# Moving the direct full-precision sub-products of the Strassen-style matmuls from the first-half input-projection groups to the two cross-attention score groups

A Trainium2 kernel in Tile, reviewed for correctness before it was run.

## The reference

~~~python
import math
import jax, jax.numpy as jnp
from jax import lax
import numpy as np
D_MODEL = 1024
BATCH = 1
SEQ = 2048
DEPTH = 1
MEM_LEN = 256
ATT_WIDTH = D_MODEL // 2
HEAD_DIM = 64
N_ATT_HEADS = ATT_WIDTH // HEAD_DIM
CONV_WIDTH = D_MODEL - ATT_WIDTH
CONV_K = 3
DILATED_PATTERNS = ((128, 1), (512, 4), (2048, 16))
N_MEM_HEADS = 4
MEM_HEAD_DIM = D_MODEL // N_MEM_HEADS
D_FF = 4 * D_MODEL
NORM_EPS = 1e-6
NEG_INF = -1e30
IN_COLS = 3 * ATT_WIDTH + 3 * CONV_WIDTH
kernel_name = "hybrid_dilated_attn_shortconv_block"
def rms_norm(x, g):
    xf = x.astype(jnp.float32)
    y = xf * lax.rsqrt(jnp.mean(xf * xf, axis=-1, keepdims=True) + NORM_EPS)
    return (y * g.astype(jnp.float32)).astype(x.dtype)
def dilated_window_attention(q, k, v, window, dilation):
    b, s, h, e = q.shape
    steps = window // dilation
    span = steps * dilation
    s_pad = -(-s // span) * span
    nb = s_pad // span
    pad = ((0, 0), (0, s_pad - s), (0, 0), (0, 0))
    def blocks(t):
        return jnp.pad(t, pad).reshape(b, nb, steps, dilation, h, e)
    def with_prev(t):
        prev = jnp.pad(t, ((0, 0), (1, 0), (0, 0), (0, 0), (0, 0), (0, 0)))[:, :-1]
        return jnp.concatenate([prev, t], axis=2)
    qb = blocks(q)
    kk = with_prev(blocks(k))
    vv = with_prev(blocks(v))
    scale = 1.0 / math.sqrt(e)
    scores = jnp.einsum('bnqrhe,bnkrhe->bnrhqk', qb, kk).astype(jnp.float32) * scale
    i = jnp.arange(steps)[:, None]
    j = jnp.arange(2 * steps)[None, :]
    band = (j >= i) & (j <= i + steps)
    has_prev = (jnp.arange(nb) > 0)[:, None, None]
    valid = band[None] & (has_prev | (j[None] >= steps))
    scores = jnp.where(valid[None, :, None, None], scores, NEG_INF)
    lse = jax.nn.logsumexp(scores, axis=-1)
    p = jnp.exp(scores - lse[..., None]).astype(v.dtype)
    o = jnp.einsum('bnrhqk,bnkrhe->bnqrhe', p, vv)
    o = o.reshape(b, s_pad, h, e)[:, :s]
    lse = jnp.transpose(lse, (0, 1, 4, 2, 3)).reshape(b, s_pad, h)[:, :s]
    return o, lse
def short_gated_conv(bg, cg, xc, conv_w):
    u = cg * xc
    up = jnp.pad(u, ((0, 0), (CONV_K - 1, 0), (0, 0)))
    s = u.shape[1]
    conv = sum(up[:, tap:tap + s] * conv_w[tap] for tap in range(CONV_K))
    return bg * conv
def hybrid_mixer(h, w_in, conv_w, g_attn_out, g_conv_out, w_out):
    b, s, _ = h.shape
    proj = h @ w_in
    q, k, v, bg, cg, xc = jnp.split(proj, 6, axis=-1)
    q = q.reshape(b, s, N_ATT_HEADS, HEAD_DIM)
    k = k.reshape(b, s, N_ATT_HEADS, HEAD_DIM)
    v = v.reshape(b, s, N_ATT_HEADS, HEAD_DIM)
    outs, lses = [], []
    for window, dilation in DILATED_PATTERNS:
        o, lse = dilated_window_attention(q, k, v, window, dilation)
        outs.append(o)
        lses.append(lse)
    mix_w = jax.nn.softmax(jnp.stack(lses, axis=0), axis=0)
    attn = jnp.einsum('pbsh,pbshe->bshe', mix_w, jnp.stack(outs, axis=0).astype(jnp.float32))
    attn = attn.astype(h.dtype).reshape(b, s, ATT_WIDTH)
    conv = short_gated_conv(bg, cg, xc, conv_w)
    merged = jnp.concatenate([rms_norm(attn, g_attn_out), rms_norm(conv, g_conv_out)], axis=-1)
    return merged @ w_out
def memory_cross_attention(h, mem_n, w_q_mem, w_kv_mem, w_o_mem):
    b, s, _ = h.shape
    q = (h @ w_q_mem).reshape(b, s, N_MEM_HEADS, MEM_HEAD_DIM)
    kv = mem_n @ w_kv_mem
    k, v = jnp.split(kv, 2, axis=-1)
    k = k.reshape(b, MEM_LEN, N_MEM_HEADS, MEM_HEAD_DIM)
    v = v.reshape(b, MEM_LEN, N_MEM_HEADS, MEM_HEAD_DIM)
    scores = jnp.einsum('bshe,bmhe->bhsm', q, k).astype(jnp.float32) / math.sqrt(MEM_HEAD_DIM)
    p = jax.nn.softmax(scores, axis=-1).astype(v.dtype)
    o = jnp.einsum('bhsm,bmhe->bshe', p, v).reshape(b, s, D_MODEL)
    return o @ w_o_mem
def squared_relu_mlp(h, w_up, w_down):
    a = jax.nn.relu(h @ w_up)
    return (a * a) @ w_down
def setup_inputs(seed: int = 0) -> dict:
    key = jax.random.key(seed)
    ks = jax.random.split(key, 17)
    f32 = jnp.float32
    def dense(k, fan_in, shape, gain=1.0):
        return jax.random.normal(k, shape, f32) * (gain * fan_in ** -0.5)
    def gain(k, n):
        return 1.0 + 0.02 * jax.random.normal(k, (n,), f32)
    return {
        "x": jax.random.normal(ks[0], (BATCH, SEQ, D_MODEL), f32),
        "mem": jax.random.normal(ks[1], (BATCH, MEM_LEN, D_MODEL), f32),
        "g_mix": gain(ks[2], D_MODEL),
        "w_in": dense(ks[3], D_MODEL, (D_MODEL, IN_COLS)),
        "conv_w": dense(ks[4], CONV_K, (CONV_K, CONV_WIDTH)),
        "g_attn_out": gain(ks[5], ATT_WIDTH),
        "g_conv_out": gain(ks[6], CONV_WIDTH),
        "w_out": dense(ks[7], D_MODEL, (D_MODEL, D_MODEL), 0.5),
        "g_xattn": gain(ks[8], D_MODEL),
        "g_mem": gain(ks[9], D_MODEL),
        "w_q_mem": dense(ks[10], D_MODEL, (D_MODEL, D_MODEL)),
        "w_kv_mem": dense(ks[11], D_MODEL, (D_MODEL, 2 * D_MODEL)),
        "w_o_mem": dense(ks[12], D_MODEL, (D_MODEL, D_MODEL), 0.5),
        "g_mlp": gain(ks[13], D_MODEL),
        "w_up": dense(ks[14], D_MODEL, (D_MODEL, D_FF)),
        "w_down": dense(ks[15], D_FF, (D_FF, D_MODEL), 0.5),
        "g_final": gain(ks[16], D_MODEL),
    }
def reference(x, mem, g_mix, w_in, conv_w, g_attn_out, g_conv_out, w_out,
              g_xattn, g_mem, w_q_mem, w_kv_mem, w_o_mem,
              g_mlp, w_up, w_down, g_final):
    for _ in range(DEPTH):
        x = x + hybrid_mixer(rms_norm(x, g_mix), w_in, conv_w, g_attn_out, g_conv_out, w_out)
        x = x + memory_cross_attention(rms_norm(x, g_xattn), rms_norm(mem, g_mem),
                                       w_q_mem, w_kv_mem, w_o_mem)
        x = x + squared_relu_mlp(rms_norm(x, g_mlp), w_up, w_down)
    return rms_norm(x, g_final)
_drawn_inputs = setup_inputs
def setup_inputs(seed=0):
    import zlib
    import numpy as np
    out = dict(_drawn_inputs(seed))
    spreads = {}
    factors = {'g_mix': 3.424,
     'g_attn_out': 8.0,
     'g_conv_out': 8.0,
     'g_xattn': 8.0,
     'g_mem': 8.0,
     'g_mlp': 4.941,
     'g_final': 2.866}
    for name, (base, spread) in spreads.items():
        noise = np.random.default_rng([zlib.crc32(name.encode()), seed]).standard_normal(out[name].shape)
        drawn = base * np.exp(spread * noise) if base else spread * noise
        out[name] = __import__('jax').numpy.asarray(drawn.astype(out[name].dtype))
    for name, factor in factors.items():
        out[name] = (out[name] * factor).astype(out[name].dtype)
    return out
~~~

## The kernel before

This version passed the check below.

Parts that the change does not touch are left out, as marked.

~~~python
import concourse.bass as bass
from concourse import mybir
F32 = mybir.dt.float32
F32R = mybir.dt.float32r
AF = mybir.ActivationFunctionType
OP = mybir.AluOpType
AX = mybir.AxisListType
PSUM = bass.MemoryType.PSUM
T, D, FF, J = 2048, 1024, 4096, 256
KC = D // 128
NTB = T // 512
HT = 1024
EPS = 1e-6
NEG = -1e30
NPAGE, NW, NS = 20, 6, 10
def f(ap):
    return ap.bitcast(F32)
class Later:
    def __init__(self):
        self.t, self.n, self.todo = 0, 0, []
    def at(self, d, fn, *args):
        self.todo.append((self.t + d, self.n, fn, args))
        self.n += 1
    def tick(self):
        self.t += 1
        due = sorted(x for x in self.todo if x[0] <= self.t)
        self.todo = [x for x in self.todo if x[0] > self.t]
        for _, _, fn, args in due:
            fn(*args)
    def flush(self):
        while self.todo:
            self.tick()
def body(tc, a, out):
    with tc.manual_schedule():
        _body(tc, a, out)
def _body(tc, a, out):
    nc = tc.nc
    pe, dve, act, pool, sp = nc.tensor, nc.vector, nc.scalar, nc.gpsimd, nc.sync
    cp = tc.alloc_tile_pool(name="const", bufs=1)
    dp = tc.alloc_tile_pool(name="dram", bufs=1, space=bass.MemoryType.DRAM)
    mp = tc.alloc_tile_pool(name="main", bufs=1)
    pp = tc.alloc_tile_pool(name="psum", bufs=1, space=PSUM)
    lt = Later()
    later, tick = lt.at, lt.tick
    def page(shape, dt=F32):
        return mp.tile(shape, dt, name="pg", tag="pg", bufs=NPAGE)
    def w4(shape, dt=F32):
        return mp.tile(shape, dt, name="w4", tag="w4", bufs=NW)
    def s2(shape, dt=F32):
        return mp.tile(shape, dt, name="s2", tag="s2", bufs=NS)
    def bank(shape=(128, 512)):
        return pp.tile(list(shape), F32, name="ps", tag="ps", bufs=8)
    def const(name, shape):
        t = cp.tile(shape, F32, name=name)
        sp.dma_start(t, a[name])
        return t
    vd = dp.tile([3, T, 512], F32, name="vd")
    qkd = dp.tile([4, 4, 128, T], F32, name="qkd")
    bgd = dp.tile([NTB, 128, 4, 512], F32, name="bgd")
    ud = dp.tile([2, 128, 4, 512], F32, name="ud")
    cvd = dp.tile([4, 128, T], F32, name="cvd")
    atd = dp.tile([4, 128, T], F32, name="atd")
    x1d = dp.tile([KC, 128, T], F32, name="x1d")
    aqd = dp.tile([2, 2, 128, 4, 512], F32, name="aqd")
    wbd = dp.tile([2, 2, 128, 4, 512], F32, name="wbd")
    ptd = dp.tile([2, 2, 2, 128, 4, 512], F32, name="ptd")
    x2d = dp.tile([KC, 128, T], F32, name="x2d")
    memd = dp.tile([128, KC, J], F32, name="memd")
    mzd = dp.tile([4, 2, 3, 2, T], F32, name="mzd")
    btd = dp.tile([4, 3, 2, T], F32, name="btd")
    def split(hi, lo, src, eng=None):
        act.activation(hi, src, AF.Copy)
        (eng or dve).tensor_tensor(lo, src, f(hi), OP.subtract)
    def mm3(ps, items):
        n = len(items)
        for i, (wh, wl, xh, xl) in enumerate(items):
            pe.matmul(ps, wh, xh, start=i == 0, stop=False)
            pe.matmul(ps, wh, xl, start=False, stop=False)
            pe.matmul(ps, wl, xh, start=False, stop=i == n - 1)
    def rsqrt(dst, src, n, width):
        tmp = cp.tile([128, 32], F32, name="tmp", bufs=2)
        ms, s, r, t = (tmp[:, i * n:(i + 1) * n] for i in range(4))
        dve.tensor_scalar(ms, src, 1.0 / width, EPS, OP.mult, OP.add)
        act.activation(s, ms, AF.Sqrt)
        dve.reciprocal(r, s)
        dve.tensor_tensor(t, r, r, OP.mult)
        dve.tensor_tensor(t, t, ms, OP.mult)
        dve.tensor_scalar(t, t, -0.5, 1.5, OP.mult, OP.add)
        dve.tensor_tensor(dst, r, t, OP.mult)
    def rows(acc, to=None):
        n = acc.shape[1] // 128
        if to is None:
            to = cp.tile([128, 4], F32, name="rsum", bufs=3)[:, :n]
        tp = bank()[:, :n * 128]
        for j in range(n):
            pe.transpose(tp[:, j * 128:j * 128 + 128], acc[:, j * 128:j * 128 + 128], ident)
        dve.tensor_reduce(to, tp.rearrange("p (j c) -> p j c", c=128), op=OP.add, axis=AX.X)
        return to
    def rows_pe(acc):
        st = bank()
        n = acc.shape[1] // 128
        for j in range(n):
            pe.matmul(st[:, j:j + 1], acc[:, j * 128:j * 128 + 128], ones, start=True, stop=True)
        return st[:, :n]
    def bcast(r):
        rb = bank()
        n = r.shape[1]
        for j in range(n):
            pe.transpose(rb[:, j * 128:j * 128 + 128], r[:, j:j + 1].to_broadcast([128, 128]), ident)
        return rb[:, :n * 128]
    def rvec():
        return cp.tile([128, 8], F32, name="rvec", bufs=4)
    def addsq(acc, c, eng=None):
        if acc is None:
            acc = s2([128, c.shape[1]])
            act.activation(acc, c, AF.Square)
            return acc
        sq = s2([128, c.shape[1]])
        act.activation(sq, c, AF.Square)
        (eng or pool).tensor_tensor(acc, acc, sq, OP.add)
        return acc
    class Weights:
        def __init__(self, srcs, deep):
            self.srcs, self.deep, self.raw, self.hl = srcs, deep, {}, {}
        def load(self, i):
            if i >= len(self.srcs) or i in self.raw:
                return
            i -= i % 2
            t = page([128, 2, KC, 128])
            for j in range(2):
                self.raw[i + j] = t[:, j]
                sp.dma_start(t[:, j], self.srcs[i + j].rearrange("p (k c) -> p k c", k=KC))
        def split(self, i):
            if i < len(self.srcs) and i not in self.hl:
                self.load(i)
                self.hl[i] = w4([128, KC, 128], F32R), w4([128, KC, 128], F32R)
                for j, e in enumerate((dve if i else pool, pool)):
                    split(*(t_[:, 4 * j:4 * j + 4] for t_ in (*self.hl[i], self.raw[i])), e)
        def get(self, i):
            for d in range(2 + self.deep):
                self.split(i + d)
            for d in range(2, 7):
                self.load(i + d)
            return self.hl[i]
    order = (1, 2, 6, 7, 4, 5, 3)
    QUAD = [(0, 0), (0, 1), (1, 0), (1, 1)]
    DST = {1: (0, 0), 2: (0, 0), 6: (0, 1), 7: (1, 1), 4: (1, 0), 5: (1, 1), 3: (0, 1)}
    DONE = (2, 4, 5, 3)
    KIND = dict(enumerate(["vg", "ux", "qk"] * 2 + [None] * 2 + ["w", "w", "s", "s", "o", "o"] + ["up", "down"] * 8, -2))
    NS_ = len(KIND) - 2
    KEEP = {g: kd in ("ux", "qk", "up") or g == 1 for g, kd in KIND.items()}
    BQ = {g: {} for g in KIND}
    WQ, WP, OP_, S2_, TS, C = {}, {}, {}, {}, {}, {}
    LOOK = 4
    WHOLE = {(g, p) for g in range(-2, 12) if KIND[g] and (g in (-1,0)) for p in ((4, 5) if g == -2 else (2, 4))}
    bk, pss, OUT = {}, {}, {}
    WSUM = ({3: (-2, -1, 4, 5), 2: (-2, -1, 4, 5), 1: (14, 15, 16, 17), 4: (18, 19, 20, 21)},
            {3: (-2, -1, 2, 4), 2: (-2, 0, 3, 5), 1: (10, 13, 14, 17), 4: (18, 19, 20, 21)})
    OSUM = ({3: (0, 1, 2, 3), 2: (0, 1, 2, 3), 4: (6, 7, 8, 9), 1: (10, 11, 12, 13)},
            {3: (7, 7, 8, 8), 4: (11, 11, 12, 12), 1: (15, 15, 16, 16)})
    def w_load(g, i, j):
        WQ[g, i, j] = t_ = page([128, 4, 512])
        kd = KIND[g]
        if kd == "s":
            for m in range(4):
                t0 = g % 2 * HT + i * 512 + m * 128
                sp.dma_start(t_[:, m].rearrange("p (k c) -> p k c", k=4),
                             x1d[4 * j:4 * j + 4, :, t0:t0 + 128].rearrange("k p c -> p k c"))
        elif kd == "o":
            sp.dma_start(t_, wbd[i, j])
        else:
            src, r = {"vg": ("w_in", 0), "ux": ("w_in", 8), "qk": ("w_in", 16), "w": ("w_out", 0)}.get(kd, ("w_" + kd, (g - 12) // 2 % 4 * 8))
            if kd == "w":
                j = 1 - j
            sp.dma_start(t_, a[src][r + 4 * i:r + 4 * i + 4, :, j * 512:j * 512 + 512].rearrange("m p c -> p m c"))
    def w_src(g, p, m):
        return S2_[m] if p in (6, 3) else WQ[g, *{1: (0, 0), 2: (0, 1), 7: (0, 0), 4: (1, 1), 5: (1, 0)}[p]][:, m]
    def w_hi(n):
        g, r = divmod(n, 28)
        p, m = order[r // 4], r % 4
        if (g, p) in WHOLE:
            return
        src = w_src(g, p, m)
        if KIND[g] == "vg" and m > 1:
            WP[n] = t_ = page([128, 2, 4, 256], F32R) if m == 2 else WP[n - 1]
            hi, lo = (t_[:, l, :, m % 2 * 128:m % 2 * 128 + 128] for l in range(2))
            src = src.rearrange("p (k c) -> p k c", k=4)
        else:
            WP[n] = t_ = w4([128, 2, 4, 128], F32R)
            hi, lo = (t_[:, l].rearrange("p k c -> p (k c)") for l in range(2))
        act.activation(hi, src, AF.Copy)
        WP["lo", n] = lo, src, hi
    def w_lo(n, eng):
        if (n // 28, order[n % 28 // 4]) in WHOLE:
            return
        lo, src, hi = WP.pop(("lo", n))
        eng.tensor_tensor(lo, src, f(hi), OP.subtract)
    def w_sum(g, i, m):
        a11, a12, a21, a22 = (WQ[g, i_, j][:, m] for i_, j in QUAD)
        eng = pool if g == 6 and m > 1 else dve
        if i == 3:
            eng.tensor_tensor(a11, a11, a21, OP.subtract)
        if i == 2:
            S2_[m] = s2([128, 512])
            eng.tensor_tensor(S2_[m], a22, a11, OP.subtract)
        if i == 1:
            dve.tensor_tensor(a21, a21, a22, OP.add)
        if i == 4:
            dve.tensor_tensor(S2_[m], a12, S2_[m], OP.subtract)
    def o_sum(g, i, k):
        b11, b12, b21, b22 = (BQ[g][q][:, k] for q in QUAD)
        if g == -2:
            x, kx, y, op, to = {3: (b22, 4, b12, OP.subtract, b12), 2: (b11, 0, b12, OP.add, b11),
                                4: (b21, 4, b11, OP.subtract, b21), 1: (b22, 4, b11, OP.subtract, b11)}[i]
            dve.scalar_tensor_tensor(to, x, g_mix[:, kx + k:kx + k + 1], y, op0=OP.mult, op1=op)
            return
        if KEEP[g]:
            x, y, op = {3: (b12, b11, OP.subtract), 4: (b21, b12, OP.subtract), 1: (b22, b12, OP.subtract)}[i]
            to = TS[g, i, k] = s2([128, 512])
        else:
            x, y, op, to = {3: (b22, b12, OP.subtract, b12), 2: (b11, b12, OP.add, b11),
                            4: (b21, b11, OP.subtract, b21), 1: (b22, b11, OP.subtract, b11)}[i]
        dve.tensor_tensor(to, x, y, op)
    def o_src(g, p, k):
        if KEEP[g] and p in (7, 4, 5):
            return TS[g, {7: 3, 4: 4, 5: 1}[p], k]
        q = ({1: (0, 0), 2: (1, 0), 6: (0, 1), 3: (1, 1)} if KEEP[g] else
             {1: (0, 0), 2: (1, 0), 6: (0, 0), 7: (0, 1), 4: (1, 0), 5: (0, 0), 3: (1, 1)})[p]
        return BQ[g][q][:, k]
    def o_hi(o, k):
        g, r = divmod(o, 7)
        p = order[r]
        if (g, p) in WHOLE:
            return
        if k == 0:
            OP_[o] = [page([128, 4, 512], F32R) for l in range(2)]
        src = o_src(g, p, k)
        hi, lo = (OP_[o][l][:, k] for l in range(2))
        gk = {1: k, 2: 4 + k, 3: 4 + k}.get(p) if g == -2 else None
        if gk is None:
            act.activation(hi, src, AF.Copy)
        else:
            act.activation(hi, src, AF.Copy, scale=g_mix[:, gk:gk + 1])
        OP_["lo", o, k] = lo, src, hi, gk
    def o_lo(o, k, eng):
        if (o // 7, order[o % 7]) in WHOLE:
            return
        lo, src, hi, gk = OP_.pop(("lo", o, k))
        if gk is None:
            eng.tensor_tensor(lo, src, f(hi), OP.subtract)
        else:
            eng.scalar_tensor_tensor(lo, src, g_mix[:, gk:gk + 1], f(hi), op0=OP.mult, op1=OP.subtract)
    plan, post = {}, {}
    def put(n, *job):
        plan.setdefault(n, []).append(job)
    def after(n, *job):
        post.setdefault(n, []).append(job)
    def w_eng(n):
        g = n // 28
        if g == -2:
            return dve if n in (V0 + 13, V0 + 15, V0 + 17) else pool
        return dve if n % 4 == 1 and (KIND[g] in ("ux", "up", "down") and g != 19 or g == 10) else pool
    steps = [n for n in range(-56, NS_ * 28) if KIND[n // 28]]
    W0, V0 = 6 * 28, -56
    def w_at(n):
        if W0 <= n < W0 + 4:
            return W0 + (-2, -1, 0, 0)[n - W0], W0 + (-1, 0, 0, 1)[n - W0]
        if V0 + 8 <= n < V0 + 12:
            return (V0 + 7 + (n - V0 - 8) // 2,) * 2
        return n - LOOK, n - LOOK + 1
    def o_at(n, k):
        if n == V0:
            return n - 4, n - 4
        if n == V0 + 8:
            return (V0 + 6 + k // 2,) * 2
        return n - 4 + k // 2, n - 3 + k // 2
    for n in steps:
        put(w_at(n)[0], w_hi, n)
        if n % 4 == 0:
            for k in range(4):
                put(o_at(n, k)[0], o_hi, n // 4, k)
    put(V0 + 4, lambda: x_half())
    for n in steps:
        put(w_at(n)[1], w_lo, n, w_eng(n))
        if n % 4 == 0:
            for k in range(4):
                put(o_at(n, k)[1], o_lo, n // 4, k, dve)
    for g in KIND:
        if KIND[g]:
            for fn, tab in ((w_sum, WSUM[KEEP[g]]), (o_sum, OSUM[KEEP[g]])):
                for i, ds in tab.items():
                    for m, d in enumerate(ds):
                        if g == 6 and i in (2, 3):
                            d = (1, 2, 4, 5)[m] if fn is w_sum else (3, 3, 4, 4)[m]
                        if g == -2 and i in (2, 3):
                            d = (6 if fn is w_sum else 5) + m // 2
                        if g == -2 and fn is o_sum and i == 4:
                            d = 8 + m
                        put(28 * g + d, fn, g, i, m)
        if KIND[g] and g + 1 < NS_ and KIND[g + 1]:
            for d, q in ((13, (0, 0)), (19, (1, 1)), (21, (1, 0)), (22, (0, 1))):
                after(28 * g + d, w_load, g + 1, *q)
    def ahead(n):
        for fn, *args in plan.pop(n, ()):
            fn(*args)
    def behind(n):
        for fn, *args in post.pop(n, ()):
            fn(*args)
    def done(n):
        g, r = divmod(n, 28)
        OUT[KIND[g]](g, order[r // 4], r % 4, pss.pop(n))
    def step(n, prev=True):
        if prev:
            done(n - 1)
        ahead(n)
        pss[n] = mlp_mm(n)
        behind(n)
        tick()
    def mlp_mm(n, cols=slice(0, 512), mid=None):
        r = n % 28
        p, m = order[r // 4], r % 4
        if cols.start == 0:
            if p in (1, 2, 5):
                bk[p, m] = bank()
        ps = bk[{6: 1, 7: 1, 4: 1, 3: 5}.get(p, p), m][:, cols]
        if (n // 28, p) in WHOLE:
            return whole_mm(n, p, m, ps)
        wt, o = WP[n], OP_[n // 4]
        if KIND[n // 28] == "vg" and m > 1:
            for t in range(2):
                ts = slice((2 * m - 4 + t) * 128, (2 * m - 3 + t) * 128)
                for k in range(4):
                    for j, (l, x) in enumerate(((0, 0), (0, 1), (1, 0))):
                        pe.matmul(ps[:, t * 256:t * 256 + 256], o[x][:, k, ts], wt[:, l, k],
                                  start=t == k == j == 0 and p in (1, 2, 5), stop=k == 3 and j == 2, skip_group_check=True)
            return ps
        for k in range(4):
            for j, (l, x) in enumerate(((0, 0), (0, 1), (1, 0))):
                pe.matmul(ps, wt[:, l, k], o[x][:, k, cols], start=k == 0 and j == 0 and p in (1, 2, 5),
                          stop=k == 3 and j == 2, skip_group_check=True)
            if mid and k == 1:
                mid()
        return ps
    def whole_mm(n, p, m, ps):
        g = n // 28
        for t in range(2 if KIND[g] == "vg" and m > 1 else 1):
            for k in range(4):
                x, to = o_src(g, p, k), ps
                w = w_src(g, p, m)[:, k * 128:k * 128 + 128]
                if KIND[g] == "vg" and m > 1:
                    b = 2 * m - 4 + t
                    qi = {2: (0, 1), 4: (1, 1), 5: (1, 0)}[p]
                    w, x = x[:, b * 128:b * 128 + 128], WQ[g, *qi][:, 2:4, k * 128:k * 128 + 128]
                    to = ps[:, t * 256:t * 256 + 256].rearrange("p (j c) -> p j c", j=2)
                pe.matmul(to, w, x, start=t == k == 0 and p in (1, 2, 5), stop=k == 3, skip_group_check=True)
# ... lines 356 to 368 left out
    XH = [{}, {}]
# ... lines 370 to 376 left out
    g_mix = cp.tile([128, KC], F32, name="g_mix")
# ... lines 378 to 384 left out
    ones = cp.tile([128, 1], F32, name="ones")
    dve.memset(ones, 1.0)
    dummy = cp.tile([128, 1], F32, name="dummy")
# ... lines 388 to 406 left out
    r1 = cp.tile([128, 16], F32, name="r1")
    r1s = cp.tile([128, 16], F32, name="r1s")
    ss2 = cp.tile([128, 16], F32, name="ss2")
    rc = cp.tile([128, 16], F32, name="rc")
# ... lines 411 to 483 left out
    U, BG, CY = {}, {}, {}
# ... lines 485 to 602 left out
    K, QT, VT = {}, {}, {}
# ... lines 604 to 639 left out
    QO = (0, 2, 4, 6, 8, 9, 11, 13)
# ... lines 641 to 646 left out
    def qk(i):
        pr, pat, b = units[i]
        if pat == 2 and b == 0:
            stat[pr] = cp.tile([128, 2, 96], F32, name="stat", bufs=2)
# ... lines 651 to 661 left out
        S = bank()
        Sm = s2([128, 512])
        P = s2([128, 512])
# ... lines 665 to 721 left out
    def pv(i):
# ... lines 723 to 729 left out
        V = VT[pr, pat]
# ... lines 731 to 784 left out
    def comb_tb(pr, tb, eng, bts):
        ts = slice(tb * 512, tb * 512 + 512)
        N = [NT[pr, i] for i in range(3)]
# ... lines 788 to 854 left out
    A = {}
# ... lines 856 to 905 left out
    WS = Weights([a["w_kv"][i] for i in range(8, 16)] + [a["w_o"][i] for i in range(8)], True)
# ... lines 907 to 929 left out
    R = {}
# ... lines 931 to 953 left out
    PT = {}
# ... lines 955 to 957 left out
    def soft_out(g, p, m, ps):
# ... lines 959 to 961 left out
        P = C[g, i, j][:, m]
# ... lines 963 to 966 left out
        sm = cp.tile([128, 8], F32, name="small", bufs=6)
# ... lines 968 to 992 left out
    X, Y = [{}, {}], {}
    ssr = {}
    FIN = 14
# ... lines 996 to 1074 left out
    XLD = {(0, 0): 4, (1, 0): 6, (1, 1): 12, (0, 1): 13}
    XSC = {(0, 0): (9, 11, 13, 15), (1, 0): (20, 21, 22, 23), (1, 1): (21, 22, 23, 24), (0, 1): (27, 28, 29, 30)}
# ... lines 1077 to 1093 left out
    B = {}
# ... lines 1095 to 1239 left out
def kernel(**inputs):
# ... lines 1241 to 1246 left out
    aps = {n: nc.dram_tensor(n, v.shape, mybir.dt.from_np(v.dtype), kind="ExternalInput").ap()
           for n, v in arrays.items()}
    out = nc.dram_tensor("out_0_dram", (KC, 128, T), F32, kind="ExternalOutput").ap()
# ... lines 1250 to 1257 left out
~~~

## The change

Each large matmul group runs as seven block products, normally as three float32r matmuls on hi/lo halves that ScalarE, VectorE and GpSimd prepare. Products listed in `WHOLE` skip that preparation and feed the fp32 operands straight to TensorE through `whole_mm`. The change gives this treatment to products 2 and 4 of the score groups 8 and 9, and returns groups -1 and 0 to the split path. The aim is to shift work from the elementwise engines to TensorE in the score phase.

~~~diff
--- before.py
+++ after.py
@@ -151,9 +151,9 @@
     KEEP = {g: kd in ("ux", "qk", "up") or g == 1 for g, kd in KIND.items()}
     BQ = {g: {} for g in KIND}
     WQ, WP, OP_, S2_, TS, C = {}, {}, {}, {}, {}, {}
     LOOK = 4
-    WHOLE = {(g, p) for g in range(-2, 12) if KIND[g] and (g in (-1,0)) for p in ((4, 5) if g == -2 else (2, 4))}
+    WHOLE = {(g, p) for g in range(-2, 12) if KIND[g] and (g in (8,9)) for p in ((4, 5) if g == -2 else (2, 4))}
     bk, pss, OUT = {}, {}, {}
     WSUM = ({3: (-2, -1, 4, 5), 2: (-2, -1, 4, 5), 1: (14, 15, 16, 17), 4: (18, 19, 20, 21)},
             {3: (-2, -1, 2, 4), 2: (-2, 0, 3, 5), 1: (10, 13, 14, 17), 4: (18, 19, 20, 21)})
     OSUM = ({3: (0, 1, 2, 3), 2: (0, 1, 2, 3), 4: (6, 7, 8, 9), 1: (10, 11, 12, 13)},
~~~

## The check

The check is the build for the chip, then a run in the instruction-level simulator with its race detector on. The run must end, and the outputs must be finite and agree with the reference within bounds. The ways it can end:

A. it passes
B. a data race: two accesses to the same memory (SBUF, PSUM or DRAM) that nothing orders, a PSUM bank conflict among them
C. a semaphore race: a wait that different increments can meet, or an increment or clear that is not ordered with a wait and can change what the wait sees
D. deadlock or hang: instructions wait on each other for ever, whether the build finds the cycle, the simulator stops, or the run times out
E. NaN or inf turns up in an output or on the way
F. wrong values: finite, but they differ from the reference by more than the check allows
G. a read of memory that was never written or still holds another tile's data, or an access out of bounds
H. the build refuses the kernel: no space, an operand or instruction that the hardware rules do not allow, or a check of the builder such as low-precision accumulation
I. the chip stops the program with an error

## The review, before the run

**What moves.** `KIND` makes -1 "ux", 0 "qk", 8 and 9 "s". `KEEP` is true for -1 and 0 and false for 8 and 9. The old members kept their operand quadrants intact; the new ones transform them in place.

**Operand of product 2 in groups 8 and 9 (least trusted).**
- In `order`, product 2 occupies steps 4 to 7 of a group, one per m. `whole_mm` calls `o_src(g, p, k)` in each of these steps. Without `KEEP`, p=2 maps to quadrant (1, 0), that is `b21`, and all four k are read every step.
- The non-KEEP `o_sum` has `4: (b21, b11, OP.subtract, b21)`, which overwrites `b21`. `OSUM[0]` schedules it with `4: (6, 7, 8, 9)`.
- `step` runs `ahead(n)` before `mlp_mm(n)`. So `b21[:,0]` is replaced before the m=2 matmuls at step 6, and `b21[:,1]` before the m=3 matmuls at step 7.
- Steps 4 and 5 (m=0, 1) read raw data. At m=2, k=0 is already `b21 - b11`. At m=3, k=0 and k=1 are.
- The split path is safe because `o_at` places the `o_hi` copies at steps 0 and 1 and `o_lo` at 1 and 2, long before step 6.
- Groups -1 and 0 were safe because `KEEP` sends the difference to `TS[g, i, k] = s2(...)` and leaves `b21` raw.
- The only shift of sum 4 is `if g == -2 and fn is o_sum and i == 4: d = 8 + m`, which does not cover 8 or 9.

Tile sees the DVE write and the later PE reads and orders them as emitted. The result is therefore deterministic and race-free, but it is the wrong operand.

**Size of the error.** Product 2 should be `a12*b21` for output quadrant (0, 0). By then `b11` holds `b11 + b22 - b12`. For operand blocks of similar, independent size that is three times the variance of one block. One wrong chunk of eight gives an error near 0.61 of the score standard deviation (m=2); two give about 0.87 (m=3).

With `g_xattn` and `g_mem` both scaled by 8, scores have a standard deviation near 64, so softmax is almost one-hot. The error reorders the winners. It touches two of four heads for tokens 256–511 and 1280–1535, a quarter of the sequence. No tolerance absorbs that.

**Product 4 in groups 8 and 9.** Steps 16 to 19 read `b21` after sum 4 has finished at step 9, which is the intended transformed operand. Safe.

**Weights.** p=2 reads `WQ[g,0,1]` and p=4 reads `WQ[g,1,1]`; `w_sum` writes only a11, a21 and `S2_`. Safe.

**Shapes and dtypes.** For "s", `w` is 128 columns of a `page` tile and the output is a full 512-column bank. `page` defaults to F32 and the fp32 path already ran for the old groups. A narrowed `cols` call would break `whole_mm`, but the excerpt shows none for these steps.

**PSUM.** The `start`/`stop` rules match the split path: banks open at p in (1, 2, 5) with k=0. No two accumulation groups share a bank in a new way.

**Page slots.** In groups 8 and 9 the (1, 0) operand page lives to step 19 rather than 14, and the (1, 1) weight page to 19 rather than 17. The two `OP_` pages for product 4, live from 12 to 19, are gone, so pressure does not rise.

Groups -1 and 0 regain two `OP_` pages per product. Two products in flight (4) plus WQ (4) plus BQ (4) make 12 of 20 before other users. Groups 2 and 3 already run the same kinds fully split. Hidden early-phase pages leave a small deadlock risk.

**w4 and s2.** Groups -1 and 0 return to the per-step `w4` use of groups 2 and 3. Their `TS` tiles are freed sooner. Safe.

**NaN.** Wrong scores are still finite, and softmax over them should stay finite.

Chances: A 3%, B 1%, C 0%, D 5%, E 2%, F 85%, G 1%, H 3%, I 0%.

Forecast: F.

## The result

The version gave wrong values.

~~~text
output 0 (1, 2048, 1024): relative error 3.129e-01 (under 2e-2 is asked for); farthest at (0, 971, 282): 1.5526267290115356 for -8.577033996582031
~~~

## Why

**The fault.** The change puts `(8, 2)`, `(8, 4)`, `(9, 2)` and `(9, 4)` into `WHOLE`. Groups 8 and 9 are kind "s", for which `KEEP` is false. For product 2, `o_src` then returns `BQ[g][1, 0]`, the quadrant b21, and `whole_mm` reads all four chunks of it in each of steps 4 to 7.

The in-place sum `4: (b21, b11, OP.subtract, b21)` overwrites the same quadrant, at steps `4: (6, 7, 8, 9)` for k = 0 to 3. `step` calls `ahead(n)` before `mlp_mm(n)`, so the subtraction comes first:

- Steps 4 and 5 (m = 0, 1) read raw b21.
- Step 6 (m = 2) reads chunk 0 already as b21 − b11.
- Step 7 (m = 3) reads chunks 0 and 1 that way.

At that point b11 holds b11 + b22 − b12, from sums 3 and 2. Product 2 should be a12·b21, so one or two of its four contraction chunks are wrong. The access order is fixed, so the result is a finite wrong score.

The split path avoids this: `o_at` puts the reads for product 2 at steps 0 to 2. Groups -1 and 0 avoided it because `KEEP` sends the difference to `TS`.

**From there to the message.** With `g_xattn` and `g_mem` scaled by 8, scores have a standard deviation near 64 and the softmax is almost one-hot, so the wrong chunks change which memory slot wins. A relative error far above 2e-2 follows, and 3.129e-01 is a plausible size for partly wrong attention in a quarter of the tokens.

**What does not fit.** By `w_load` and `DST`, product 2 reaches rows i = 0. With m = 2, 3 these are tokens 256–511 and 1280–1535. The farthest element is at token 971 = 512 + 3·128 + 75, which as a position in `x1d` is group 8, i = 1, m = 3. By the reference the later stages act per token, so this fault alone does not put a large error there if `x1d` and the output share one token order.

At least three explanations remain open:

- Left-out code orders tokens differently.
- Left-out code rewrites an operand of product 4 before its later direct reads at steps 16 to 19. Product 4 lands in (1, 0) and is the only other direct product of these groups.
- Groups -1 and 0, back on the split path, read an operand earlier than left-out code prepares it.

The lines printed show no fault in the last two: sum 4 ends at step 9, `w_sum` never writes a22, and groups 2 and 3 already run the same kinds split.

**Repair.** No repair is shown. Restoring `(g in (-1,0))` gives the version that passed.

A small edit that keeps the idea and, on the printed schedule, removes the product 2 fault extends the existing delay to `if g in (-2, 8, 9) and fn is o_sum and i == 4: d = 8 + m` (not run). Sum 4 then runs at steps 8 to 11, after the last product 2 read at step 7 and before product 4 at step 16. For each k it still comes two steps before sum 1 overwrites b11 at 10 to 13. Dropping product 2 from `WHOLE` for groups 8 and 9 would also remove that fault (not run). Because of token 971, neither edit is shown to be enough.

## On a chip

Yes: the product 2 fault is an order written into the program, a correctly ordered subtraction before the matmul that needed the old bytes, so a chip would use the same wrong operand, and this fault by itself gives it no error to report. This rests on the kernel's code; no chip run is shown.

## The review in hindsight

The forecast was right. The deciding step was to put the schedule of the in-place sum beside the new read steps: "`b21[:,0]` is replaced before the m=2 matmuls at step 6, and `b21[:,1]` before the m=3 matmuls at step 7." It also checked why groups -1 and 0 had been safe (`KEEP`) and why the split path was safe (`o_at`), so the difference was pinned to one operand.

Two statements lacked their conditions. The review limited the damage to "tokens 256–511 and 1280–1535", and the farthest element is at token 971, outside both ranges. If `x1d` keeps the output's token order, then by `w_load` 971 belongs to i = 1, m = 3, which product 2 does not reach.

The range follows from the printed `w_load` and `DST`, but it assumes that `x1d` and the output keep one token order and that nothing else is wrong. Product 4 was called "Safe" from the printed sums alone. The page's other writers were not visible, so that verdict should have been conditional on the left-out code.

## What to carry to other kernels

When a change drops an early private copy and lets the consumer read the source directly, the source must hold the value that the copy held at every direct read, up to the last. List every write to it by step and compare with every new read step, including whether the write is emitted before or after the read within one step. A group that keeps its operands and a group that overwrites them cannot be exchanged in such a list without that check. Afterwards, compare the reported position with the region the fault can reach.
